# A change to a kernel

A Trainium2 kernel in Tile. Each change is traced through the code before it is run; then its result is given, and at the end why.

## The inputs

From the reference program:

~~~python
D_MODEL = 1024
BATCH = 1
SEQ = 512
DEPTH = 1
MLA_HEADS = 4
QK_NOPE = 128
QK_ROPE = 64
V_HEAD = 128
Q_LORA = 256
KV_LORA = 256
QK_HEAD = QK_NOPE + QK_ROPE
MLA_WIDTH = MLA_HEADS * V_HEAD
HG_HEADS = 4
HG_DK = 128
HG_DV = 128
HG_FDIM = HG_HEADS * HG_DK
HG_WIDTH = HG_HEADS * HG_DV
CHUNK = 64
D_MIX = MLA_WIDTH + HG_WIDTH
D_FF = -(-8 * D_MODEL // (3 * 256)) * 256
PLE_DIM = 256
ROPE_THETA = 10000.0
EPS = 1e-6
Q_BLOCK = 128
IN_SIZES = (Q_LORA, KV_LORA, QK_ROPE, HG_FDIM, HG_FDIM, HG_FDIM, HG_WIDTH, HG_WIDTH)
D_IN = sum(IN_SIZES)
IN_SPLITS = tuple(int(v) for v in np.cumsum(IN_SIZES)[:-1])
CHUNK_2 = 128
RET_HEADS = 4
RET_DK = 128
RET_DV = 256
RET_QK_W = RET_HEADS * RET_DK
RET_V_W = RET_HEADS * RET_DV
SGU_GROUPS = 4
SGU_W = 1024
SGU_GW = SGU_W // SGU_GROUPS
D_FF_2 = 2816
CONV_W = 3
ROPE_BASE = 10000.0
IN_SPLITS_2 = (RET_QK_W, RET_QK_W, RET_V_W, RET_V_W, SGU_W, SGU_W, D_MODEL, D_MODEL)
IN_W = sum(IN_SPLITS_2)
_drawn_inputs = setup_inputs
def setup_inputs(seed=0):
    out = dict(first_inputs(seed))
    for name, value in second_inputs(seed + 1).items():
        if name != "x":
            out[name + "_2"] = value
    return out
def setup_inputs(seed=0):
    import zlib
    import numpy as np
    out = dict(_drawn_inputs(seed))
    spreads = {}
    factors = {'g_qa': 8.0,
     'g_kva': 7.536,
     'g_qn': 8.0,
     'g_kn': 8.0,
     'lb_param': 64.0,
     'g_ple': 200.0,
     'sgu_ln_b_2': 141.113,
     'b_spatial_2': 138.977,
     'conv_b_2': 48.056,
     'g_hgo': 8.0,
     'g_ffn': 6.804,
     'g_pre_mix_2': 12.14,
     'sgu_ln_g_2': 53.878,
     'g_post_mix_2': 35.559,
     'g_pre_ffn_2': 18.945,
     'g_post_ffn_2': 39.094,
     'w_ple_gate': 3.7,
     'ret_decay_logit_2': 8.0}
    for name, (base, spread) in spreads.items():
        noise = np.random.default_rng([zlib.crc32(name.encode()), seed]).standard_normal(out[name].shape)
        drawn = base * np.exp(spread * noise) if base else spread * noise
        out[name] = __import__('jax').numpy.asarray(drawn.astype(out[name].dtype))
    for name, factor in factors.items():
        out[name] = (out[name] * factor).astype(out[name].dtype)
    return out
~~~

## The kernel

This version passes the check below. Parts that the changes do not touch are left out, as marked.

~~~python
from contextlib import ExitStack
import numpy as np
import concourse.bass as bass
import concourse.tile as tile
from concourse import mybir
from concourse.masks import make_identity
F32 = mybir.dt.float32
F32R = mybir.dt.float32r
I32 = mybir.dt.int32
AF = mybir.ActivationFunctionType
ALU = mybir.AluOpType
AX = mybir.AxisListType
S = 512
D = 1024
KD = 8
FF = 2816
KF = 22
EPS = 1e-6
ROPE_BASE = 10000.0
GV = {}
def _col(name, n):
    GV[name] = (sum(w for _, w in GV.values()), n)
# ... lines 23 to 29 left out
NGV = sum(w for _, w in GV.values())
TWO_PI = 2.0 * np.pi
# ... lines 32 to 34 left out
MAGIC = float(1.5 * 2.0**23)
TAPS = None
def _body(ctx, tc, A, out):
    nc = tc.nc
    ACT, DVE, PE, POOL = nc.scalar, nc.vector, nc.tensor, nc.gpsimd
    const = ctx.enter_context(tc.tile_pool(name="const", bufs=1))
    wraw = ctx.enter_context(tc.tile_pool(name="wraw", bufs=4))
    whi = ctx.enter_context(tc.tile_pool(name="whi", bufs=3))
    wlo = ctx.enter_context(tc.tile_pool(name="wlo", bufs=3))
    act = ctx.enter_context(tc.tile_pool(name="act", bufs=NSLOT))
    small = ctx.enter_context(tc.tile_pool(name="small", bufs=6))
    psum = ctx.enter_context(tc.tile_pool(name="psum", bufs=8, space=bass.MemoryType.PSUM))
    cnt = [0]
    def T(dt=F32, name=None):
        cnt[0] += 1
        return act.tile([128, 512], dt, tag="a", name=f"{name or 'a'}_{cnt[0]}")
    def SM(n, tag=None):
        cnt[0] += 1
        return small.tile([128, n], F32, tag=f"s{n}", name=f"s{cnt[0]}")
    def PA():
        cnt[0] += 1
        return psum.tile([128, 512], F32, tag="ps", name=f"ps{cnt[0]}")
    clock = [0.0]
    marks = {}
    def mark(key, lat=0.0):
        marks[key] = clock[0] + lat
    def spend(us):
        clock[0] += us
    def run_streams(gens):
        live = [[g, 0.0, None] for g in gens]
        while live:
            best = None
            for st in live:
                if st[2] is not None:
                    if st[2] not in marks:
                        continue
                    st[1] = max(st[1], marks[st[2]])
                    st[2] = None
                if st[1] <= clock[0]:
                    best = st
                    break
            if best is None:
                ready = [st for st in live if st[2] is None]
                best = min(ready, key=lambda st: st[1])
                clock[0] = best[1]
            try:
                y = next(best[0])
                if isinstance(y, tuple):
                    best[2] = y[1]
                else:
                    best[1] = clock[0] + y
            except StopIteration:
                live.remove(best)
    def go(gen):
        try:
            while True:
                next(gen)
        except StopIteration as e:
            return e.value
    def tap(name, t, n=512):
        if TAPS is not None and name in TAPS:
            nc.sync.dma_start(out=TAPS[name], in_=t)
    def sl(j, n=128):
        return slice(j * n, (j + 1) * n)
    gv = const.tile([128, NGV], F32, name="gv")
    ACT.dma_start(out=gv, in_=A["gv"])
    def G(name, k=0):
        c = GV[name][0] + k
        return gv[:, c:c + 1]
    def GR(name):
        c, n = GV[name]
        return gv[:, c:c + n]
    ident = const.tile([128, 128], F32, name="ident")
    make_identity(nc, ident)
    ones = const.tile([128, 128], F32, name="ones")
    DVE.memset(ones, 1.0)
    blk = const.tile([128, 2], F32, name="blk")
# ... lines 112 to 114 left out
    mhalf = const.tile([128, 32], F32, name="mhalf")
    DVE.memset(mhalf, -0.5)
    def wfetch(src, n=1024):
        cnt[0] += 1
        raw = wraw.tile([128, 1024], F32, tag="wr", name=f"wr{cnt[0]}")
        nc.sync.dma_start(out=raw[:, :n], in_=src)
        return raw, n
    def wsplit(raw, n):
        hi = whi.tile([128, 1024], F32R, tag="wh", name=f"wh{cnt[0]}")
        ACT.copy(hi[:, :n], raw[:, :n])
        lo = wlo.tile([128, 1024], F32R, tag="wl", name=f"wl{cnt[0]}")
        DVE.tensor_tensor(lo[:, :n], raw[:, :n], hi[:, :n].bitcast(F32), ALU.subtract)
        return hi, lo
    def wload(src, n=1024):
        return wsplit(*wfetch(src, n))
    def MM(ps, l, r, start, stop, rate=4, **kw):
        spend(max(ps.shape[-1] * 4.2e-4 * rate, 0.21))
        PE.matmul(ps, l, r, start=start, stop=stop, **kw)
    def TR(ps, src):
        spend(0.11)
        PE.transpose(ps, src, ident)
    def mm3(ps, w, c0, x, first, last):
        wh, wl = w
        xh, xl = x
        MM(ps, wh[:, c0:c0 + 128], xh, first, False, 1)
        MM(ps, wh[:, c0:c0 + 128], xl, False, False, 1)
        MM(ps, wl[:, c0:c0 + 128], xh, False, last, 1)
    def g_fm(src, m, ops, w=None):
        nk = len(ops)
        ps = PA()
        for k0 in range(0, nk, 8):
            kn = min(8, nk - k0)
            w = w or wload(src[m, :, k0 * 128:(k0 + kn) * 128], kn * 128)
            for k in range(kn):
                mm3(ps, w, k * 128, ops[k0 + k], k0 + k == 0, k0 + k == nk - 1)
                if k % 2:
                    yield 0.0
            w = None
        return ps
    def g_tm(src, g, ops):
        nk = len(ops)
        ps = [PA() for _ in range(4)]
        for k0 in range(0, nk, 2):
# ... lines 158 to 167 left out
        return ps
    def gemm_fm(src, m, ops):
        return go(g_fm(src, m, ops))
    def split(src):
        hi = T(F32R, "hi")
        ACT.copy(hi, src)
        lo = T(F32R, "lo")
        DVE.tensor_tensor(lo, src, hi[:].bitcast(F32), ALU.subtract)
        return hi, lo
    def split_g(src, g):
        hi = T(F32R, "hi")
        ACT.activation(hi, src, AF.Identity, scale=g)
        lo = T(F32R, "lo")
        DVE.scalar_tensor_tensor(lo, src, g, hi[:].bitcast(F32), ALU.mult, ALU.subtract)
        return hi, lo
    def colsum(ps, col, stride, sqs, rhs=None):
        for j in range(4):
            for i, s in enumerate(sqs):
                r = rhs[i] if rhs is not None else ones[:, 0:1]
                c = col + j * stride
                MM(ps[:, c:c + 1], s[:, sl(j)], r, i == 0, i == len(sqs) - 1)
    def rsqrt(dst, src, n):
        POOL.tensor_tensor(dst, src, mhalf[:, :n], ALU.pow)
    def bcast(ps, cols):
        for j in range(4):
            MM(ps[:, sl(j)], cols(j), ident, True, True)
    class SumSq:
        def __init__(self):
            self.acc = None
            self.parts = []
        def add(self, sq, last=False):
            if last or self.acc is None and not self.parts:
                self.parts.append(sq)
            else:
                n = T(name="sq")
                POOL.tensor_tensor(n, self.parts[0], sq, ALU.add)
                self.parts[0] = n
    def g_rms_r(parts, n):
        ps = PA()
        colsum(ps, 0, 1, parts)
        v = SM(4)
        DVE.tensor_scalar(v, ps[:, 0:4], 1.0 / n, EPS, ALU.mult, ALU.add)
        r = SM(4)
        rsqrt(r, v, 4)
        yield 2.2
        return r
    def g_rms_pb(parts, n):
        r = yield from g_rms_r(parts, n)
        pb = PA()
        bcast(pb, lambda j: r[:, j:j + 1].to_broadcast([128, 128]))
        return r, pb
    def g_rms_bc(parts, n, res):
        r, pb = yield from g_rms_pb(parts, n)
        rb = T(name="rbc")
        ACT.copy(rb, pb)
        res.append(r)
        res.append(rb)
    def rms_bc(parts, n):
        res = []
        go(g_rms_bc(parts, n, res))
        return res
    def norm_ops(xs, gname):
        ss = SumSq()
        ops = []
        for k, x in enumerate(xs):
            ops.append(split_g(x, G(gname, k)))
            sq = T(name="sq")
            ACT.activation(sq, x, AF.Square)
            ss.add(sq, last=(k == len(xs) - 1))
        return ops, ss.parts
    xs = []
    for k in range(KD):
        x = T(name="x")
        nc.sync.dma_start(out=x, in_=A["xT"][k])
        xs.append(x)
        if k == 0:
            w_first = wfetch(A["w_in_a"][0])
    ops = []
    for k in range(KD):
        ops.append(split_g(xs[k], G("g_mix", k)))
        if k == 0:
            w_first = wsplit(*w_first)
    res1 = []
    def norm_first():
        ss = SumSq()
        for k in range(KD):
            sq = T(name="sq")
            ACT.activation(sq, xs[k], AF.Square)
            ss.add(sq, last=(k == KD - 1))
        yield 5.0
        yield from g_rms_bc(ss.parts, D, res1)
        mark("r1")
    cops = [None] * 4
    csq = [None] * 4
    Z = {}
    hv = [None] * 4
    def z_tile(m):
        ps = yield from g_fm(A["w_in_a"], m, ops, w_first if m == 0 else None)
        yield "need", "r1"
        z = T(name="z")
        DVE.tensor_tensor(z, ps, res1[1], ALU.mult)
        return z
    def silu_(z):
        sg = T(name="sg")
        ACT.activation(sg, z, AF.Sigmoid)
        POOL.tensor_tensor(z, z, sg, ALU.mult)
    def main_a():
        for m in range(4):
            c = yield from z_tile(m)
            sq = T(name="csq")
            ACT.activation(sq, c, AF.Square)
            csq[m] = sq
            cops[m] = split_g(c, G("g_qa", m) if m < 2 else G("g_kva", m - 2))
            mark(f"c{m}", 2.5)
        lbm = const.tile([128, 8], F32, name="lbm")
        lbe = const.tile([128, 16], F32, name="lbe")
        lbs = const.tile([128, 8], F32, name="lbs")
        low = const.tile([128, 8], F32, name="low")
        oml = const.tile([128, 8], F32, name="oml")
        DVE.tensor_tensor(lbm, GR("lb0"), GR("lb1"), ALU.max)
        DVE.tensor_tensor(lbe[:, 0:8], GR("lb0"), lbm, ALU.subtract)
        DVE.tensor_tensor(lbe[:, 8:16], GR("lb1"), lbm, ALU.subtract)
        ACT.activation(lbe, lbe, AF.Exp)
        DVE.tensor_tensor(lbs, lbe[:, 0:8], lbe[:, 8:16], ALU.add)
        DVE.reciprocal(lbs, lbs)
        DVE.tensor_tensor(low, lbe[:, 0:8], lbs, ALU.mult)
        DVE.tensor_scalar(oml, low, -1.0, 1.0, ALU.mult, ALU.add)
        kr = yield from z_tile(4)
        Z["kr"] = kr
        krsq = T(name="krsq")
# ... lines 298 to 300 left out
        ACT.activation(krg, kr, AF.Identity, scale=G("gk_rope"))
        Z["krg"] = krg
        mark("kr", 2.0)
        def hq_tile(h):
            z = yield from z_tile(5 + h)
            silu_(z)
            Z["hq", h] = z
        def hf_tile(h, d):
            z = yield from z_tile(9 + d * 4 + h)
            ACT.activation(z, z, AF.Sigmoid)
            c = d * 4 + h
            DVE.tensor_scalar(z, z, oml[:, c:c + 1], low[:, c:c + 1], ALU.mult, ALU.add)
            Z["hf", d, h] = z
# ... lines 314 to 329 left out
        for h in range(4):
# ... lines 331 to 333 left out
            mark(f"hg{h}", 3.0)
    def rope(src, pr):
        t1 = T(name="t1")
        POOL.tensor_tensor(t1, src, Z["cos"], ALU.mult)
        t2 = T(name="t2")
        DVE.tensor_tensor(t2, pr, Z["sin"], ALU.mult)
        DVE.tensor_tensor(t1, t1, t2, ALU.add)
        return t1
    rc = const.tile([128, 8], F32, name="rc")
    rc2 = const.tile([128, 8], F32, name="rc2")
    st = const.tile([128, 36], F32, name="st")
    ms = const.tile([128, 32], F32, name="ms")
    rqk = const.tile([128, 32], F32, name="rqk")
    sq_ = const.tile([128, 16], F32, name="sq_")
    tk = const.tile([128, 16], F32, name="tk")
    aops = [None] * 8
    def gemm_small(w, c0, xop):
        ps = PA()
        for k in range(2):
            mm3(ps, w, c0 + k * 128, xop[k], k == 0, k == 1)
        return ps
    def mla():
        qn, qsq, qr, qrsq, qrt = [], [], [], [], []
        yield "need", "c0"
        posi = act.tile([128, 512], I32, tag="a", name="posi")
        nc.sync.dma_start(out=posi, in_=A["positions"].to_broadcast([128, 512]))
        invf = const.tile([128, 1], F32, name="invf")
# ... lines 361 to 365 left out
        for shift in (0.25, 0.0):
# ... lines 367 to 380 left out
            rotm = const.tile([128, 128], F32, name="rotm")
# ... lines 382 to 427 left out
        krr = rope(Z["krg"], pr)
        pst = PA()
        for h in range(4):
            colsum(pst, h * 4, 1, [qsq[h], qrsq[h // 2]], [ones[:, 0:1], blk[:, h % 2:h % 2 + 1]])
            yield 0.5
        for h in range(4):
# ... lines 434 to 436 left out
        DVE.tensor_copy(st, pst[:, 0:36])
        for h in range(4):
            DVE.tensor_tensor(ms[:, sl(h, 4)], st[:, sl(h, 4)], rc2[:, 0:4], ALU.mult)
            DVE.tensor_tensor(ms[:, 16 + h * 4:20 + h * 4], st[:, 16 + h * 4:20 + h * 4], rc2[:, 4:8], ALU.mult)
            DVE.tensor_tensor(ms[:, 16 + h * 4:20 + h * 4], ms[:, 16 + h * 4:20 + h * 4], st[:, 32:36], ALU.add)
        DVE.tensor_scalar(ms, ms, 1.0 / 192, EPS, ALU.mult, ALU.add)
        rsqrt(rqk, ms, 32)
        for h in range(4):
            DVE.scalar_tensor_tensor(sq_[:, sl(h, 4)], rqk[:, sl(h, 4)], 192.0 ** -0.5, rc[:, 0:4], ALU.mult, ALU.mult)
            DVE.tensor_tensor(tk[:, sl(h, 4)], rqk[:, 16 + h * 4:20 + h * 4], rc[:, 4:8], ALU.mult)
        wv = wload(A["w_kvv"])
        mv = []
        for j in range(4):
            ps = PA()
            for k in range(2):
                xh, xl = cops[2 + k]
                c = sl(k, 512)
                MM(ps, xh[:, sl(j)], wv[0][:, c], k == 0, False, 1)
                MM(ps, xh[:, sl(j)], wv[1][:, c], False, False, 1)
                MM(ps, xl[:, sl(j)], wv[0][:, c], False, k == 1, 1)
            v = T(name="mv")
            ACT.activation(v, ps, AF.Identity, scale=rc[:, 4 + j:5 + j])
            mv.append(v)
            yield 0.0
        yield 4.0
        kn, kro = [None] * 4, [None] * 2
        for t2 in range(2):
            for h in (2 * t2, 2 * t2 + 1):
                pb = PA()
                bcast(pb, lambda j: tk[:, h * 4 + j:h * 4 + j + 1].to_broadcast([128, 128]))
                t = T(name="kn")
                DVE.tensor_tensor(t, kraw[h], pb, ALU.mult)
                kn[h] = t
            pb = PA()
            rk2 = T(name="rk2")
            for hh in range(2):
                for j in range(4):
                    c = 16 + (2 * t2 + hh) * 4 + j
                    POOL.tensor_copy(rk2[:, j * 128 + hh * 64:j * 128 + hh * 64 + 64], rqk[:, c:c + 1].to_broadcast([128, 64]))
            bcast(pb, lambda j: rk2[:, sl(j)])
            t = T(name="kro")
            DVE.tensor_tensor(t, krr, pb, ALU.mult)
            kro[t2] = t
            yield 0.0
        yield 2.0
        pav = None
        pend = []
        for i in range(17):
            if i < 16:
                h, qt = divmod(i, 4)
                rows = slice(64 * (h % 2), 64 * (h % 2) + 64)
                ps = PA()
                MM(ps, qn[h][:, sl(qt)], kn[h], True, False)
                MM(ps, qr[h // 2][rows, sl(qt)], kro[h // 2][rows, :], False, True)
                mx = SM(1)
                DVE.reduce_max(mx, ps, AX.X)
# ... lines 493 to 503 left out
            if i >= 1:
                h, qt, p = pend.pop(0)
                if qt == 0:
                    pav = PA()
                pt = PA()
                for kt in range(4):
                    TR(pt[:, sl(kt)], p[:, sl(kt)])
                pT = T(name="pT")
                DVE.tensor_copy(pT, pt)
                yield 1.0
                for kt in range(4):
                    MM(pav[:, sl(qt)], mv[kt][:, sl(h)], pT[:, sl(kt)], kt == 0, kt == 3)
                if qt == 3:
                    aops[h] = split(pav)
                yield 0.0
    mk = const.tile([128, 2, 512], I32, name="mk")
    nc.sync.dma_start(out=mk, in_=A["gla_mask"])
    rmask = const.tile([128, 512], F32, name="rmask")
    DVE.memset(rmask, 1.0)
    DVE.memset(rmask[:, 0:512:64], 0.0)
    Abuf = [[T(name=f"Ab{d}{i}") for i in range(2)] for d in range(2)]
    for d in range(2):
        for i in range(2):
            POOL.memset(Abuf[d][i], 0.0)
    def v3(t):
        return t[:].rearrange("p (n c) -> p n c", c=64)
    def gla_prep(h, d):
        f, q = Z["hf", d, h], Z["hq", h]
        k = T(name="gk")
        DVE.tensor_scalar(k, f, -1.0, 1.0, ALU.mult, ALU.add)
# ... lines 534 to 539 left out
        mid, last = (31, 63) if d == 0 else (32, 0)
# ... lines 541 to 545 left out
        ACT.activation(d1, d1, AF.Exp, scale=-1.0)
# ... lines 547 to 557 left out
    def gla():
# ... lines 559 to 561 left out
        yield 8.0
        yield "need", "hv"
        po = None
        for idx, (h, d) in enumerate(seq):
            if idx + 1 < len(seq):
                h2, d2_ = seq[idx + 1]
                yield "need", f"hf{d2_}{h2}"
                preps.append(gla_prep(h2, d2_))
            qi, ki, kd, qe, dec = preps[idx]
            pa = PA()
            for j in range(4):
                MM(pa[:, sl(j)], ki[:, sl(j)], qi[:, sl(j)], True, True)
            Ab = Abuf[d][h % 2]
            DVE.copy_predicated(Ab, mk[:, d, :], pa)
            pk = PA()
            for j in range(4):
                TR(pk[:, sl(j)], kd[:, sl(j)])
            kT = T(name="kT")
            ACT.copy(kT, pk)
            yield 1.5
            order = list(range(8)) if d == 0 else list(range(7, -1, -1))
            Sb = [T(name="S0"), T(name="S1")]
            prev = None
            inter = []
            pkv = None
            for i, n in enumerate(order[:7]):
                if i % 4 == 0:
                    pkv = PA()
                rows = slice(64 * (n % 2), 64 * (n % 2) + 64)
                pr = pkv[:, sl(i % 4)]
                MM(pr, kT[rows, sl(n // 2)], hv[n // 2][rows, sl(h)], True, True)
                cur = Sb[i // 4][:, sl(i % 4)]
                if prev is None:
                    DVE.tensor_copy(cur, pr)
                else:
                    DVE.scalar_tensor_tensor(cur, prev, dec[:, n:n + 1], pr, ALU.mult, ALU.add)
                prev = cur
# ... lines 599 to 617 left out
    def gla_out():
        for h in range(4):
            yield "need", f"o{h}"
            sq, og = Z["o", h]
            r, pb = yield from g_rms_pb([sq], 128)
            DVE.tensor_tensor(og, og, pb, ALU.mult)
            yield "need", f"hg{h}"
            DVE.tensor_tensor(og, og, Z["hg", h], ALU.mult)
            aops[4 + h] = split(og)
    run_streams([norm_first(), mla(), gla_out(), gla(), main_a()])
    def residual(xs, src, ops, gname):
        ss = SumSq()
        nx, nops = [], []
# ... lines 631 to 640 left out
    xs, ops, sqp = residual(xs, A["w_o"], aops, "g_ffn")
    for m in range(KD):
        tap(f"x1_{m}", xs[m])
    hops = []
    def ffn(res):
        for j in range(KF):
# ... lines 647 to 659 left out
            hops.append(split(u))
    def norm_side(parts, key, res, lat=1.0):
        yield lat
        yield from g_rms_bc(parts, D, res)
        mark(key)
    def with_norm(parts, key, main, lat=1.0):
        res = []
        run_streams([norm_side(parts, key, res, lat), main(res)])
        return res
    with_norm(sqp, "ffn", ffn)
    xs, ops, sqp = residual(xs, A["w_down"], hops, "g_ple")
# ... lines 671 to 677 left out
    ss = SumSq()
    nx, nops = [], []
# ... lines 680 to 699 left out
    xs, ops, sqp = nx, nops, ss.parts
    for m in range(KD):
        tap(f"x3_{m}", xs[m])
    lg = const.tile([128, 8], F32, name="lg")
    ta = const.tile([128, 8], F32, name="ta")
    tb = const.tile([128, 8], F32, name="tb")
    td = const.tile([128, 8], F32, name="td")
    DVE.tensor_scalar(ta, GR("logit"), -1.0, None, ALU.mult)
    DVE.tensor_tensor(ta, ta, GR("logit"), ALU.min)
    ACT.activation(ta, ta, AF.Exp)
    DVE.tensor_scalar(tb, ta, 2.0, None, ALU.add)
    DVE.reciprocal(tb, tb)
# ... lines 712 to 716 left out
        DVE.tensor_scalar(tb, tb, 2.0 / i, None, ALU.add)
    DVE.tensor_tensor(tb, tb, ta, ALU.mult)
    DVE.tensor_scalar(lg, GR("logit"), 0.0, None, ALU.min)
    DVE.tensor_tensor(lg, lg, tb, ALU.subtract)
    dc = const.tile([128, 8], F32, name="dc")
    ACT.activation(dc, lg, AF.Exp, scale=128.0)
    rt = const.tile([128, 4, 128], F32, name="rt")
    nc.sync.dma_start(out=rt, in_=A["ret_tab"])
    pc = const.tile([128, 2], F32, name="pc")
    nc.sync.dma_start(out=pc, in_=A["ret_col"])
    zeta = const.tile([128, 8], F32, name="zeta")
    for d in range(2):
        DVE.tensor_scalar(zeta[:, sl(d, 4)], lg[:, sl(d, 4)], pc[:, d:d + 1], None, ALU.mult)
    ACT.activation(zeta, zeta, AF.Exp)
    xi = const.tile([128, 8, 128], F32, name="xi")
    dm = const.tile([128, 4, 128], F32, name="dm")
    for h in range(4):
        for d in range(2):
            c = d * 4 + h
            ACT.activation(xi[:, c, :], rt[:, 2 + d, :], AF.Exp, scale=lg[:, c:c + 1])
        DVE.tensor_scalar(dm[:, h, :], rt[:, 0, :], lg[:, h:h + 1], None, ALU.mult)
        DVE.scalar_tensor_tensor(dm[:, h, :], rt[:, 1, :], lg[:, 4 + h:5 + h], dm[:, h, :], ALU.mult, ALU.add)
    ACT.activation(dm, dm, AF.Exp)
    c2 = T(name="c2")
    s2 = T(name="s2")
    nc.sync.dma_start(out=c2, in_=A["rot2_cos"])
    nc.sync.dma_start(out=s2, in_=A["rot2_sin"])
    c2k, s2k = T(name="c2k"), T(name="s2k")
    res2 = []
    def norm_c():
        yield 1.0
        yield from g_rms_bc(sqp, D, res2)
        r2b = res2[1]
        DVE.scalar_tensor_tensor(c2k, c2, 128.0 ** -0.5, r2b, ALU.mult, ALU.mult)
        DVE.scalar_tensor_tensor(s2k, s2, 128.0 ** -0.5, r2b, ALU.mult, ALU.mult)
        DVE.tensor_tensor(c2, c2, r2b, ALU.mult)
        DVE.tensor_tensor(s2, s2, r2b, ALU.mult)
        mark("r2")
    q2, k2 = [None] * 4, [None] * 4
# ... lines 756 to 765 left out
    def main_c():
# ... lines 767 to 786 left out
        def sv_group(g):
            pv = yield from g_tm(A["w_in2_sv"], g, ops)
            for j in range(4):
                t = T(name="sv")
                ACT.activation(t, pv[j], AF.Gelu_apprx_tanh, scale=res2[0][:, j:j + 1])
                DVE.bn_stats(svst[j][:, sl(g, 6)], t)
                sv[j][g] = t
        def g_tile(m):
            ps = yield from g_fm(A["w_in2_g"], m, ops)
            z = T(name="g2")
            DVE.tensor_tensor(z, ps, res2[1], ALU.mult)
            s_ = T(name="g2s")
            ACT.activation(s_, z, AF.Sigmoid)
            POOL.tensor_tensor(z, z, s_, ALU.mult)
            sgt[m] = z
            mark(f"g{m}", 3.5)
# ... lines 803 to 817 left out
        for m in range(KD):
# ... lines 819 to 823 left out
            mark(f"u{m}", 0.0)
    def v4(t):
        return t[:].rearrange("p (n c) -> p n c", c=128)
    def ret():
        for h in range(4):
# ... lines 829 to 831 left out
            for n in range(4):
                MM(pss[:, sl(n)], k2[h][:, sl(n)], q2[h][:, sl(n)], True, True)
            sd = T(name="sd")
            DVE.tensor_tensor(v4(sd), v4(pss), dm[:, h:h + 1, :].to_broadcast([128, 4, 128]), ALU.mult)
            pk = PA()
            for n in range(4):
                TR(pk[:, sl(n)], k2[h][:, sl(n)])
            qx, kzs = [], []
            for d in range(2):
                c = d * 4 + h
                kz = T(name="kz")
                ACT.activation(kz, pk, AF.Identity, scale=zeta[:, c:c + 1])
                kzs.append(kz)
            for d in range(2):
                c = d * 4 + h
                t = T(name="qx")
                POOL.tensor_tensor(v4(t), v4(q2[h]), xi[:, c:c + 1, :].to_broadcast([128, 4, 128]), ALU.mult)
                qx.append(t)
            yield 2.0
            Rs = []
            for d in range(2):
                c = d * 4 + h
                order = [0, 1, 2, 3] if d == 0 else [3, 2, 1, 0]
                Rt = [T(name="R0"), T(name="R1")]
                R = {}
                prev = None
                pkv = None
                for i, n in enumerate(order[:3]):
                    if i % 2 == 0:
                        pkv = PA()
                    pr = pkv[:, sl(i % 2, 256)]
                    MM(pr, kzs[d][:, sl(n)], vh[n], True, True)
                    cur = Rt[i // 2][:, sl(i % 2, 256)]
                    if prev is None:
# ... lines 866 to 902 left out
            Z["on", h] = on
            mark(f"on{h}", 5.5)
    def ret_out():
        for h in range(4):
            yield "need", f"on{h}"
            on = Z["on", h]
            for i in range(2):
                yield "need", f"g{2 * h + i}"
                pt = PA()
                for n in range(4):
                    TR(pt[:, sl(n)], on[n // 2][:, (n % 2) * 256 + i * 128:(n % 2) * 256 + i * 128 + 128])
                y = T(name="y")
                DVE.tensor_tensor(y, pt, sgt[2 * h + i], ALU.mult)
                yops[2 * h + i] = split(y)
                yield 0.0
    def sgu():
        prs = PA()
        MM(prs, ones, wst, True, True)
        rsb = T(name="rsb")
        ACT.copy(rsb, prs)
        yield "need", "sv"
        for m in range(KD):
            yield "need", f"u{m}"
            grp = m // 2
            pm = PA()
            for j in range(4):
                MM(pm[:, sl(j)], sv[j][m // 4][:, sl(m % 4)], wst[:, sl(grp)], True, True)
            tb_ = SM(128)
            DVE.scalar_tensor_tensor(tb_, rsb[:, sl(grp)], G("ln_b", m), bsp[:, sl(grp)], ALU.mult, ALU.add)
            y = T(name="ys")
            DVE.scalar_tensor_tensor(v4(y), v4(pm), G("ln_g", m),
                                     tb_[:].rearrange("p (o c) -> p o c", o=1).to_broadcast([128, 4, 128]),
                                     ALU.mult, ALU.add)
            DVE.tensor_tensor(y, y, ug[m], ALU.mult)
            sops[m] = split(y)
    run_streams([norm_c(), ret(), ret_out(), sgu(), main_c()])
    mrg = []
    for m in range(KD):
        pa = gemm_fm(A["w_in2_ar"], m, ops)
        s_ = T(name="ar")
        DVE.tensor_tensor(s_, pa, res2[1], ALU.mult)
        ACT.activation(s_, s_, AF.Sigmoid)
        py = gemm_fm(A["w_ret_o"], m, yops)
        DVE.tensor_tensor(s_, py, s_, ALU.mult)
        mrg.append(s_)
    mops = []
    for m in range(KD):
        pa = gemm_fm(A["w_in2_as"], m, ops)
        s_ = T(name="as")
        DVE.tensor_tensor(s_, pa, res2[1], ALU.mult)
        ACT.activation(s_, s_, AF.Sigmoid)
        py = gemm_fm(A["w_sgu_o"], m, sops)
        DVE.tensor_tensor(s_, py, s_, ALU.mult)
        DVE.tensor_tensor(s_, s_, mrg[m], ALU.add)
        mops.append(split(s_))
    def post_gemm(src, ops):
        ss = SumSq()
        ys = []
        for m in range(KD):
            ps = gemm_fm(src, m, ops)
            y = T(name="py")
            ACT.copy(y, ps)
            sq = T(name="sq")
            ACT.activation(sq, ps, AF.Square)
            ss.add(sq, last=(m == KD - 1))
            ys.append(y)
        return ys, rms_bc(ss.parts, D)[1]
    ys, pb = post_gemm(A["w_out"], mops)
    nx = []
    for m in range(KD):
        DVE.tensor_tensor(ys[m], ys[m], pb, ALU.mult)
        x = T(name="x")
        DVE.scalar_tensor_tensor(x, ys[m], G("g_post_mix", m), xs[m], ALU.mult, ALU.add)
        nx.append(x)
    xs = nx
    for m in range(KD):
        tap(f"x4_{m}", xs[m])
    ops, sqp = norm_ops(xs, "g_pre_ffn")
    r3, r3b = rms_bc(sqp, D)
    hops = []
    def conv(j):
        ps = gemm_fm(A["w_up2"], j, ops)
        hr = cvp.tile([128, 514], F32, tag="hr", name=f"hr{j}")
        POOL.memset(hr[:, 0:1], 0.0)
        POOL.memset(hr[:, 513:514], 0.0)
        DVE.tensor_tensor(hr[:, 1:513], ps, r3b, ALU.mult)
        t = T(name="cv")
        ACT.activation(t, hr[:, 1:513], AF.Identity, scale=G("cw1", j), bias=G("cb", j))
        DVE.scalar_tensor_tensor(t, hr[:, 0:512], G("cw0", j), t, ALU.mult, ALU.add)
        DVE.scalar_tensor_tensor(t, hr[:, 2:514], G("cw2", j), t, ALU.mult, ALU.add)
        return t
    cvp = ctx.enter_context(tc.tile_pool(name="cvp", bufs=2))
    for j in range(KF):
        a = conv(2 * j)
        ACT.activation(a, a, AF.Gelu_apprx_tanh)
        b = conv(2 * j + 1)
        DVE.tensor_tensor(a, a, b, ALU.mult)
        hops.append(split(a))
    ys, pb = post_gemm(A["w_down2"], hops)
    for m in range(KD):
        DVE.tensor_tensor(ys[m], ys[m], pb, ALU.mult)
        x = T(name="x")
        DVE.scalar_tensor_tensor(x, ys[m], G("g_post_ffn", m), xs[m], ALU.mult, ALU.add)
        nc.sync.dma_start(out=out[m], in_=x)
NSLOT = 69
def _fm(w):
    k, m = w.shape
    return np.ascontiguousarray(w.reshape(k // 128, 128, m // 128, 128).transpose(2, 1, 0, 3)).reshape(m // 128, 128, k)
def _tm(w):
    k, m = w.shape
    return np.ascontiguousarray(w.reshape(k // 128, 128, m // 512, 512).transpose(2, 1, 0, 3)).reshape(m // 512, 128, k * 4)
def _fmp(w, per):
    p = _fm(w)
    n, _, k = p.shape
    return np.ascontiguousarray(p.reshape(n // per, per, 128, k).transpose(0, 2, 1, 3)).reshape(n // per, 128, per * k)
def _vec(v):
    return np.ascontiguousarray(np.asarray(v).reshape(-1, 128).T)
def _pack(i):
    f = np.float32
    i = {k: np.asarray(v) for k, v in i.items()}
    cat = np.concatenate
    A = {}
# ... lines 1025 to 1041 left out
    w = i["w_in_2"]
    A["w_in2_qk"] = _fm(w[:, 0:1024])
    A["w_in2_v"] = _tm(w[:, 1024:2048])
    A["w_in2_g"] = _fm(w[:, 2048:3072])
    A["w_in2_u"] = _fm(w[:, 3072:4096])
    A["w_in2_sv"] = _tm(w[:, 4096:5120])
    A["w_in2_ar"] = _fm(w[:, 5120:6144])
    A["w_in2_as"] = _fm(w[:, 6144:7168])
    A["w_ret_o"] = _fm(i["w_ret_o_2"])
    A["w_sgu_o"] = _fm(i["w_sgu_o_2"])
    A["w_out"] = _fm(i["w_out_2"])
    inter = lambda a: a.reshape(*a.shape[:-1], 2, 22, 128).swapaxes(-3, -2).reshape(a.shape)
    A["w_up2"] = _fm(inter(i["w_up_2"]))
    A["w_down2"] = _fm(i["w_down_2"])
    A["w_spT"] = np.ascontiguousarray(i["w_spatial_2"].transpose(2, 0, 1)).reshape(128, 512)
    A["b_sp"] = i["b_spatial_2"].reshape(1, 512)
    lb = i["lb_param"].reshape(2, 1024)
    gq, gk = i["g_qn"][0], i["g_kn"][0]
    cw = inter(i["conv_w_2"])
    parts = {
        "g_mix": _vec(i["g_mix"]), "g_qa": _vec(i["g_qa"]), "g_kva": _vec(i["g_kva"]),
        "gq_nope": _vec(gq[:128]), "gq_rope": _vec(cat([gq[128:], gq[128:]])),
        "gk_nope": _vec(gk[:128]), "gk_rope": _vec(cat([gk[128:], gk[128:]])),
        "g_hgo": _vec(i["g_hgo"]), "lb0": _vec(lb[0]), "lb1": _vec(lb[1]),
        "g_ffn": _vec(i["g_ffn"]), "g_ple": _vec(i["g_ple"]), "g_pre_mix": _vec(i["g_pre_mix_2"]),
        "ln_g": _vec(i["sgu_ln_g_2"]), "ln_b": _vec(i["sgu_ln_b_2"]), "g_post_mix": _vec(i["g_post_mix_2"]),
        "g_pre_ffn": _vec(i["g_pre_ffn_2"]), "g_post_ffn": _vec(i["g_post_ffn_2"]),
        "cw0": _vec(cw[0]), "cw1": _vec(cw[1]), "cw2": _vec(cw[2]), "cb": _vec(inter(i["conv_b_2"])),
        "logit": np.broadcast_to(i["ret_decay_logit_2"].reshape(1, 8), (128, 8)),
# ... lines 1071 to 1073 left out
    A["inv_freq"] = np.ascontiguousarray(np.tile(fr, 4).reshape(128, 1))
# ... lines 1075 to 1082 left out
    A["rot2_cos"] = np.ascontiguousarray(np.tile(np.cos(ang).T, (2, 1)))
# ... lines 1084 to 1092 left out
    A["ret_tab"] = np.stack([
        np.maximum(a[None, :] - a[:, None], 0), np.maximum(a[:, None] - a[None, :], 0),
        np.tile(a + 1, (128, 1)), np.tile(128 - a, (128, 1))], 1).astype(f)
    A["ret_col"] = np.stack([127 - a, a], 1).astype(f)
    return A
def kernel(**inputs):
    import concourse.bacc as _bacc
    from concourse.bass_utils import run_bass_kernel_spmd as _run
    A = _pack(inputs)
    nc = _bacc.Bacc("TRN2", target_bir_lowering=False, num_devices=1)
    arrays, aps = {}, {}
    for n, a in A.items():
        arrays[f"in_{n}"] = a
        aps[n] = nc.dram_tensor(f"in_{n}", a.shape, mybir.dt.from_np(a.dtype), kind="ExternalInput").ap()
    out = nc.dram_tensor("out_x", (8, 128, 512), F32, kind="ExternalOutput").ap()
    with tile.TileContext(nc) as tc:
        with ExitStack() as ctx:
            _body(ctx, tc, aps, out)
    r = _run(nc, [arrays], core_ids=[0])
    o = r.results[0]["out_x"].reshape(1024, 512)
    return np.ascontiguousarray(o.T)[None]
~~~

## The check

Each version is built for the chip and then run in the instruction-level simulator with its race detector on. The run must end, and the outputs must be finite and agree with the reference within bounds. A version can fail by a data race, a semaphore race, a deadlock, NaN or inf, wrong values, a read of memory that it has not written, or a refusal by the build. The simulator fills memory that was never written with NaN and refuses most reads of bytes that still belong to an earlier tile. Tile gives a tile its slot at its first write; tiles of one tag take their slots in the order in which the code first writes them, while other ready work may be reordered; a deadlock over slots is found when the kernel is built.

## Change 1, to the kernel above

~~~diff
--- before.py
+++ after.py
@@ -39,8 +39,8 @@
     ACT, DVE, PE, POOL = nc.scalar, nc.vector, nc.tensor, nc.gpsimd
     const = ctx.enter_context(tc.tile_pool(name="const", bufs=1))
     wraw = ctx.enter_context(tc.tile_pool(name="wraw", bufs=4))
-    whi = ctx.enter_context(tc.tile_pool(name="whi", bufs=3))
-    wlo = ctx.enter_context(tc.tile_pool(name="wlo", bufs=3))
+    whi = ctx.enter_context(tc.tile_pool(name="whi", bufs=4))
+    wlo = ctx.enter_context(tc.tile_pool(name="wlo", bufs=4))
     act = ctx.enter_context(tc.tile_pool(name="act", bufs=NSLOT))
     small = ctx.enter_context(tc.tile_pool(name="small", bufs=6))
     psum = ctx.enter_context(tc.tile_pool(name="psum", bufs=8, space=bass.MemoryType.PSUM))
@@ -249,21 +249,25 @@
             w_first = wsplit(*w_first)
     res1 = []
     def norm_first():
-        ss = SumSq()
+        sq = []
         for k in range(KD):
-            sq = T(name="sq")
-            ACT.activation(sq, xs[k], AF.Square)
-            ss.add(sq, last=(k == KD - 1))
-        yield 5.0
-        yield from g_rms_bc(ss.parts, D, res1)
-        mark("r1")
+            t = T(name="sq")
+            ACT.activation(t, xs[k], AF.Square)
+            sq.append(t)
+            if k % 2:
+                eng = POOL if k % 4 == 1 else DVE
+                eng.tensor_tensor(sq[k - 1], sq[k - 1], t, ALU.add)
+        POOL.tensor_tensor(sq[0], sq[0], sq[2], ALU.add)
+        DVE.tensor_tensor(sq[4], sq[4], sq[6], ALU.add)
+        yield 11.0
+        yield from g_rms_bc([sq[0], sq[4]], D, res1)
+        mark("r1", 0.5)
     cops = [None] * 4
     csq = [None] * 4
     Z = {}
     hv = [None] * 4
     def z_tile(m):
-        ps = yield from g_fm(A["w_in_a"], m, ops, w_first if m == 0 else None)
-        yield "need", "r1"
+        ps = yield from g_fm(A["w_in_a"], m, ops)
         z = T(name="z")
         DVE.tensor_tensor(z, ps, res1[1], ALU.mult)
         return z
@@ -272,13 +276,21 @@
         ACT.activation(sg, z, AF.Sigmoid)
         POOL.tensor_tensor(z, z, sg, ALU.mult)
     def main_a():
+        pcs = []
         for m in range(4):
-            c = yield from z_tile(m)
-            sq = T(name="csq")
-            ACT.activation(sq, c, AF.Square)
-            csq[m] = sq
-            cops[m] = split_g(c, G("g_qa", m) if m < 2 else G("g_kva", m - 2))
-            mark(f"c{m}", 2.5)
+            ps = yield from g_fm(A["w_in_a"], m, ops, w_first if m == 0 else None)
+            pcs.append(ps)
+            if m < 2:
+                continue
+            yield "need", "r1"
+            for mm in ((0, 1, 2) if m == 2 else (3,)):
+                c = T(name="c")
+                DVE.tensor_tensor(c, pcs[mm], res1[1], ALU.mult)
+                sq = T(name="csq")
+                ACT.activation(sq, c, AF.Square)
+                csq[mm] = sq
+                cops[mm] = split_g(c, G("g_qa", mm) if mm < 2 else G("g_kva", mm - 2))
+                mark(f"c{mm}", 3.0)
         lbm = const.tile([128, 8], F32, name="lbm")
         lbe = const.tile([128, 16], F32, name="lbe")
         lbs = const.tile([128, 8], F32, name="lbs")
@@ -440,7 +452,8 @@
             DVE.tensor_tensor(ms[:, 16 + h * 4:20 + h * 4], st[:, 16 + h * 4:20 + h * 4], rc2[:, 4:8], ALU.mult)
             DVE.tensor_tensor(ms[:, 16 + h * 4:20 + h * 4], ms[:, 16 + h * 4:20 + h * 4], st[:, 32:36], ALU.add)
         DVE.tensor_scalar(ms, ms, 1.0 / 192, EPS, ALU.mult, ALU.add)
-        rsqrt(rqk, ms, 32)
+        rsqrt(rqk[:, 16:32], ms[:, 16:32], 16)
+        rsqrt(rqk[:, 0:16], ms[:, 0:16], 16)
         for h in range(4):
             DVE.scalar_tensor_tensor(sq_[:, sl(h, 4)], rqk[:, sl(h, 4)], 192.0 ** -0.5, rc[:, 0:4], ALU.mult, ALU.mult)
             DVE.tensor_tensor(tk[:, sl(h, 4)], rqk[:, 16 + h * 4:20 + h * 4], rc[:, 4:8], ALU.mult)
@@ -469,10 +482,8 @@
                 kn[h] = t
             pb = PA()
             rk2 = T(name="rk2")
-            for hh in range(2):
-                for j in range(4):
-                    c = 16 + (2 * t2 + hh) * 4 + j
-                    POOL.tensor_copy(rk2[:, j * 128 + hh * 64:j * 128 + hh * 64 + 64], rqk[:, c:c + 1].to_broadcast([128, 64]))
+            DVE.tensor_copy(rk2[:].rearrange("p (j h c) -> p j h c", j=4, h=2),
+                            rqk[:, 16 + t2 * 8:24 + t2 * 8].rearrange("p (h j o) -> p j h o", h=2, o=1).to_broadcast([128, 4, 2, 64]))
             bcast(pb, lambda j: rk2[:, sl(j)])
             t = T(name="kro")
             DVE.tensor_tensor(t, krr, pb, ALU.mult)
@@ -516,9 +527,10 @@
                 if qt == 3:
                     aops[h] = split(pav)
                 yield 0.0
-    mk = const.tile([128, 2, 512], I32, name="mk")
-    nc.sync.dma_start(out=mk, in_=A["gla_mask"])
-    rmask = const.tile([128, 512], F32, name="rmask")
+    mk = [act.tile([128, 512], I32, tag="a", name=f"mk{d}") for d in range(2)]
+    for d in range(2):
+        ACT.dma_start(out=mk[d], in_=A["gla_mask"][:, d, :])
+    rmask = T(name="rmask")
     DVE.memset(rmask, 1.0)
     DVE.memset(rmask[:, 0:512:64], 0.0)
     Abuf = [[T(name=f"Ab{d}{i}") for i in range(2)] for d in range(2)]
@@ -572,13 +584,13 @@
             for j in range(4):
                 MM(pa[:, sl(j)], ki[:, sl(j)], qi[:, sl(j)], True, True)
             Ab = Abuf[d][h % 2]
-            DVE.copy_predicated(Ab, mk[:, d, :], pa)
+            DVE.copy_predicated(Ab, mk[d], pa)
             pk = PA()
             for j in range(4):
                 TR(pk[:, sl(j)], kd[:, sl(j)])
             kT = T(name="kT")
             ACT.copy(kT, pk)
-            yield 1.5
+            yield 2.5
             order = list(range(8)) if d == 0 else list(range(7, -1, -1))
             Sb = [T(name="S0"), T(name="S1")]
             prev = None
@@ -720,7 +732,7 @@
     DVE.tensor_tensor(lg, lg, tb, ALU.subtract)
     dc = const.tile([128, 8], F32, name="dc")
     ACT.activation(dc, lg, AF.Exp, scale=128.0)
-    rt = const.tile([128, 4, 128], F32, name="rt")
+    rt = act.tile([128, 4, 128], F32, tag="a", name="rt")
     nc.sync.dma_start(out=rt, in_=A["ret_tab"])
     pc = const.tile([128, 2], F32, name="pc")
     nc.sync.dma_start(out=pc, in_=A["ret_col"])
@@ -728,12 +740,12 @@
     for d in range(2):
         DVE.tensor_scalar(zeta[:, sl(d, 4)], lg[:, sl(d, 4)], pc[:, d:d + 1], None, ALU.mult)
     ACT.activation(zeta, zeta, AF.Exp)
-    xi = const.tile([128, 8, 128], F32, name="xi")
-    dm = const.tile([128, 4, 128], F32, name="dm")
+    xi = [act.tile([128, 4, 128], F32, tag="a", name=f"xi{d}") for d in range(2)]
+    dm = act.tile([128, 4, 128], F32, tag="a", name="dm")
     for h in range(4):
         for d in range(2):
             c = d * 4 + h
-            ACT.activation(xi[:, c, :], rt[:, 2 + d, :], AF.Exp, scale=lg[:, c:c + 1])
+            ACT.activation(xi[d][:, h, :], rt[:, 2 + d, :], AF.Exp, scale=lg[:, c:c + 1])
         DVE.tensor_scalar(dm[:, h, :], rt[:, 0, :], lg[:, h:h + 1], None, ALU.mult)
         DVE.scalar_tensor_tensor(dm[:, h, :], rt[:, 1, :], lg[:, 4 + h:5 + h], dm[:, h, :], ALU.mult, ALU.add)
     ACT.activation(dm, dm, AF.Exp)
@@ -845,9 +857,9 @@
             for d in range(2):
                 c = d * 4 + h
                 t = T(name="qx")
-                POOL.tensor_tensor(v4(t), v4(q2[h]), xi[:, c:c + 1, :].to_broadcast([128, 4, 128]), ALU.mult)
+                POOL.tensor_tensor(v4(t), v4(q2[h]), xi[d][:, h:h + 1, :].to_broadcast([128, 4, 128]), ALU.mult)
                 qx.append(t)
-            yield 2.0
+            yield 3.0
             Rs = []
             for d in range(2):
                 c = d * 4 + h
@@ -916,6 +928,7 @@
                 yops[2 * h + i] = split(y)
                 yield 0.0
     def sgu():
+        yield "need", "v1"
         prs = PA()
         MM(prs, ones, wst, True, True)
         rsb = T(name="rsb")
@@ -955,33 +968,109 @@
         DVE.tensor_tensor(s_, py, s_, ALU.mult)
         DVE.tensor_tensor(s_, s_, mrg[m], ALU.add)
         mops.append(split(s_))
-    def post_gemm(src, ops):
-        ss = SumSq()
-        ys = []
+    def hs(hf):
+        return slice(hf * 256, hf * 256 + 256)
+    def mm_half(ps, w, ops, hf):
+        for k in range(8):
+            wh, wl = w(k)
+            xh, xl = ops[k]
+            MM(ps, wh, xh[:, hs(hf)], k == 0, False, 1)
+            MM(ps, wh, xl[:, hs(hf)], False, False, 1)
+            MM(ps, wl, xh[:, hs(hf)], False, k == 7, 1)
+            if k % 4 == 3:
+                yield 0.0
+    ys = [T(name="py") for _ in range(KD)]
+    nx = [T(name="x") for _ in range(KD)]
+    uops = [(T(F32R, "hi"), T(F32R, "lo")) for _ in range(KD)]
+    r3b = T(name="r3b")
+    ysq = {}
+    up_ps = []
+    NUP = 4
+    def main_d():
+        slabs = []
+        for hf in range(2):
+            parts = None
+            for m in range(KD):
+                if hf == 0:
+                    raw, n = wfetch(A["w_out"][m])
+                    ts = []
+                    for i in range(2):
+                        ts.append(split(raw[:, sl(i, 512)]))
+                    slabs.append(ts)
+                ts = slabs[m]
+                ps = PA()
+                yield from mm_half(ps[:, 0:256], lambda k: tuple(t[:, sl(k % 4)] for t in ts[k // 4]), mops, hf)
+                ACT.copy(ys[m][:, hs(hf)], ps[:, 0:256])
+                sq = T(name="sq")
+                ACT.activation(sq[:, 0:256], ps[:, 0:256], AF.Square)
+                if m == 0:
+                    parts = [sq]
+                elif m < KD - 1:
+                    POOL.tensor_tensor(parts[0][:, 0:256], parts[0][:, 0:256], sq[:, 0:256], ALU.add)
+                else:
+                    parts.append(sq)
+            ysq[hf] = parts
+            mark(f"y{hf}", 1.2)
+        ws = []
+        for hf in range(2):
+            yield "need", f"up{hf}"
+            for j in range(NUP):
+                if hf == 0:
+                    ws.append(wload(A["w_up2"][j]))
+                    up_ps.append(PA())
+                wh, wl = ws[j]
+                yield from mm_half(up_ps[j][:, hs(hf)], lambda k: (wh[:, sl(k)], wl[:, sl(k)]), uops, hf)
+    def half_r(parts):
+        ps = PA()
+        for j in range(2):
+            for i, q in enumerate(parts):
+                MM(ps[:, j:j + 1], q[:, sl(j)], ones[:, 0:1], i == 0, i == len(parts) - 1)
+        v = SM(2)
+        DVE.tensor_scalar(v, ps[:, 0:2], 1.0 / D, EPS, ALU.mult, ALU.add)
+        r = SM(2)
+        rsqrt(r, v, 2)
+        yield 1.8
+        pb = PA()
+        for j in range(2):
+            MM(pb[:, sl(j)], r[:, j:j + 1].to_broadcast([128, 128]), ident, True, True)
+        return pb
+    def chain(hf):
+        yield "need", f"y{hf}"
+        pb = yield from half_r(ysq[hf])
+        c = hs(hf)
+        parts = None
         for m in range(KD):
-            ps = gemm_fm(src, m, ops)
-            y = T(name="py")
-            ACT.copy(y, ps)
+            DVE.tensor_tensor(ys[m][:, c], ys[m][:, c], pb[:, 0:256], ALU.mult)
+            DVE.scalar_tensor_tensor(nx[m][:, c], ys[m][:, c], G("g_post_mix", m), xs[m][:, c], ALU.mult, ALU.add)
+            g = G("g_pre_ffn", m)
+            hi, lo = uops[m]
+            ACT.activation(hi[:, c], nx[m][:, c], AF.Identity, scale=g)
+            DVE.scalar_tensor_tensor(lo[:, c], nx[m][:, c], g, hi[:, c].bitcast(F32), ALU.mult, ALU.subtract)
             sq = T(name="sq")
-            ACT.activation(sq, ps, AF.Square)
-            ss.add(sq, last=(m == KD - 1))
-            ys.append(y)
-        return ys, rms_bc(ss.parts, D)[1]
-    ys, pb = post_gemm(A["w_out"], mops)
-    nx = []
-    for m in range(KD):
-        DVE.tensor_tensor(ys[m], ys[m], pb, ALU.mult)
-        x = T(name="x")
-        DVE.scalar_tensor_tensor(x, ys[m], G("g_post_mix", m), xs[m], ALU.mult, ALU.add)
-        nx.append(x)
+            ACT.activation(sq[:, 0:256], nx[m][:, c], AF.Square)
+            if m == 0:
+                parts = [sq]
+            elif m < KD - 1:
+                POOL.tensor_tensor(parts[0][:, 0:256], parts[0][:, 0:256], sq[:, 0:256], ALU.add)
+            else:
+                parts.append(sq)
+        mark(f"up{hf}", 2.0)
+        yield 10.0
+        pb = yield from half_r(parts)
+        ACT.copy(r3b[:, c], pb[:, 0:256])
+        mark(f"r3{hf}")
+    run_streams([chain(0), chain(1), main_d()])
     xs = nx
     for m in range(KD):
         tap(f"x4_{m}", xs[m])
-    ops, sqp = norm_ops(xs, "g_pre_ffn")
-    r3, r3b = rms_bc(sqp, D)
+    cvp = ctx.enter_context(tc.tile_pool(name="cvp", bufs=2))
     hops = []
+    gpb = [T(name="gpb") for _ in range(2)]
+    for i in range(2):
+        nc.sync.dma_start(out=gpb[i], in_=A["g_post"][:, sl(i, 512)].to_broadcast([128, 512]))
+    xt = [[T(name="xt") for _ in range(2)] for _ in range(4)]
     def conv(j):
-        ps = gemm_fm(A["w_up2"], j, ops)
+        ps = up_ps[j] if j < NUP else gemm_fm(A["w_up2"], j, uops)
         hr = cvp.tile([128, 514], F32, tag="hr", name=f"hr{j}")
         POOL.memset(hr[:, 0:1], 0.0)
         POOL.memset(hr[:, 513:514], 0.0)
@@ -991,20 +1080,61 @@
         DVE.scalar_tensor_tensor(t, hr[:, 0:512], G("cw0", j), t, ALU.mult, ALU.add)
         DVE.scalar_tensor_tensor(t, hr[:, 2:514], G("cw2", j), t, ALU.mult, ALU.add)
         return t
-    cvp = ctx.enter_context(tc.tile_pool(name="cvp", bufs=2))
     for j in range(KF):
         a = conv(2 * j)
         ACT.activation(a, a, AF.Gelu_apprx_tanh)
         b = conv(2 * j + 1)
         DVE.tensor_tensor(a, a, b, ALU.mult)
         hops.append(split(a))
-    ys, pb = post_gemm(A["w_down2"], hops)
-    for m in range(KD):
-        DVE.tensor_tensor(ys[m], ys[m], pb, ALU.mult)
-        x = T(name="x")
-        DVE.scalar_tensor_tensor(x, ys[m], G("g_post_ffn", m), xs[m], ALU.mult, ALU.add)
-        nc.sync.dma_start(out=out[m], in_=x)
-NSLOT = 69
+        if j % 2 and j < 16:
+            jj, i = divmod(j // 2, 2)
+            pt = PA()
+            for m in range(4):
+                TR(pt[:, sl(m)], xs[4 * i + m][:, sl(jj)])
+            ACT.copy(xt[jj][i], pt)
+    ssq = const.tile([128, 8], F32, name="ssq")
+    yg = [[None] * 2 for _ in range(4)]
+    NB = 4
+    for g in range(2):
+        ps = [PA() for _ in range(4)]
+        slabs = []
+        def part(j, w, k0):
+            wh, wl = w
+            for kk in range(2):
+                k = k0 + kk
+                xh, xl = hops[k]
+                c = sl(kk, 512)
+                MM(ps[j], xh[:, sl(j)], wh[:, c], k == 0, False, 1)
+                MM(ps[j], xh[:, sl(j)], wl[:, c], False, False, 1)
+                MM(ps[j], xl[:, sl(j)], wh[:, c], False, k == KF - 1, 1)
+        held = []
+        for sb in range(11):
+            w = wload(A["w_down2"][g, :, sl(sb, 1024)])
+            if sb >= 11 - NB:
+                held.append((w, 2 * sb))
+                continue
+            for j in range(4):
+                part(j, w, 2 * sb)
+        for j in range(4):
+            for w, k0 in held:
+                part(j, w, k0)
+            junk = T(name="junk")
+            c = 2 * j + g
+            ACT.activation(junk, ps[j], AF.Square, accum_out=ssq[:, c:c + 1])
+            y = T(name="yg")
+            DVE.tensor_tensor(y, ps[j], gpb[g], ALU.mult)
+            yg[j][g] = y
+            if g == 1:
+                v = SM(1)
+                DVE.tensor_tensor(v, ssq[:, c - 1:c], ssq[:, c:c + 1], ALU.add)
+                DVE.tensor_scalar(v, v, 1.0 / D, EPS, ALU.mult, ALU.add)
+                r = SM(1)
+                rsqrt(r, v, 1)
+                for i in range(2):
+                    o = T(name="o")
+                    DVE.scalar_tensor_tensor(o, yg[j][i], r[:, 0:1], xt[j][i], ALU.mult, ALU.add)
+                    (nc.sync if i else ACT).dma_start(out=out[j, :, sl(i, 512)], in_=o)
+NSLOT = 70
 def _fm(w):
     k, m = w.shape
     return np.ascontiguousarray(w.reshape(k // 128, 128, m // 128, 128).transpose(2, 1, 0, 3)).reshape(m // 128, 128, k)
@@ -1052,7 +1182,8 @@
     A["w_out"] = _fm(i["w_out_2"])
     inter = lambda a: a.reshape(*a.shape[:-1], 2, 22, 128).swapaxes(-3, -2).reshape(a.shape)
     A["w_up2"] = _fm(inter(i["w_up_2"]))
-    A["w_down2"] = _fm(i["w_down_2"])
+    A["w_down2"] = _tm(i["w_down_2"])
+    A["g_post"] = i["g_post_ffn_2"].reshape(1, 1024)
     A["w_spT"] = np.ascontiguousarray(i["w_spatial_2"].transpose(2, 0, 1)).reshape(128, 512)
     A["b_sp"] = i["b_spatial_2"].reshape(1, 512)
     lb = i["lb_param"].reshape(2, 1024)
@@ -1104,10 +1235,9 @@
     for n, a in A.items():
         arrays[f"in_{n}"] = a
         aps[n] = nc.dram_tensor(f"in_{n}", a.shape, mybir.dt.from_np(a.dtype), kind="ExternalInput").ap()
-    out = nc.dram_tensor("out_x", (8, 128, 512), F32, kind="ExternalOutput").ap()
+    out = nc.dram_tensor("out_x", (4, 128, 1024), F32, kind="ExternalOutput").ap()
     with tile.TileContext(nc) as tc:
         with ExitStack() as ctx:
             _body(ctx, tc, aps, out)
     r = _run(nc, [arrays], core_ids=[0])
-    o = r.results[0]["out_x"].reshape(1024, 512)
-    return np.ascontiguousarray(o.T)[None]
+    return r.results[0]["out_x"].reshape(1, 512, 1024)
~~~

### Trace

1. Hunks in order.
- `whi`, `wlo` go from 3 to 4 buffers (4 KiB per partition each).
- `norm_first` squares into eight `sq` tiles and sums them on POOL and DVE.
- `z_tile` loses `yield "need", "r1"`, and `main_a` holds up to three PSUM tiles in `pcs` before that need.
- `rsqrt(rqk...)` is cut into two halves, and `rk2` becomes one DVE copy.
- `mk`, `rmask`, `rt`, `xi`, `dm` move from `const` to tag "a".
- Three yields lengthen, and `sgu` needs "v1".
- `post_gemm` and `norm_ops` give way to `main_d`, `half_r` and `chain` on 256-column halves, with weight slabs in tag "a".
- `conv` uses four ready PSUM tiles.
- The last gemm becomes token-major with `gpb`, `xt`, `ssq`.
- `NSLOT` becomes 70, and the output becomes (4,128,1024).

2. Space. The added pool bytes are 8 KiB (whi, wlo) plus 2 KiB (one slot). Leaving `const` are mk 4, rmask 2, rt 2, xi 4 and dm 2 KiB, 14 in all. The sum shrinks, apart from bytes for `ssq` and tag s2. This closes.

3. `norm_first`: does any sum read an unfinished pair? k=1 adds 1 into 0 on POOL, k=3 adds 3 into 2 on DVE, k=5 adds 5 into 4 on POOL, k=7 adds 7 into 6 on DVE. The closing lines fold 2 into 0 and 6 into 4, so `[sq[0], sq[4]]` covers all eight. Tile orders the cross-engine reads.

4. `main_a` without the need in `z_tile`: could `res1[1]` be missing for m=4? `yield "need", "r1"` runs at m=2, before any multiply, and the mark stays in `marks`. At m=2 `(0, 1, 2)` are evacuated, at m=3 `(3,)`. Every `cops` and `csq` entry is filled before its mark.

5. `rk2` copy: the old column was 16 + (2·t2+hh)·4 + j, written at j·128 + hh·64. The new view takes 16+t2·8 as (h j), read as p j h o, to the destination order (j h c). For t2=1, hh=1, j=2 both give 30. The operands are SBUF on VectorE, and the values agree.

6. Moved tables. `mk[d]` is loaded from `A["gla_mask"][:, d, :]` and read by `copy_predicated`. `xi[d][:, h, :]` replaces column d·4+h, and the write and read use the same pair. Parts of `gla` and `ret` are left out, and nothing is guessed there.

7. Phase D, slots of tag "a". Which tiles live? `xs` are 8, and `xs[m][:, c]` is still read by `chain(1)`. `mops` are 16, read until hf=1, m=7. `ys` are 8, each holding both halves. `slabs` keep two `split` results of two tiles per m, so 32, because hf=1 reads `slabs[m]` again. `chain(0)` adds `nx` 8 and `uops` 16, all needed by `chain(1)` or later. During hf=0 the count is 8+16+8+32 = 64, plus at most three `sq`, 67 of 70. That much fits.

8. Where does `chain(0)` fall in the emitted order? An MM of 256 columns at rate 1 costs max(0.1075, 0.21) = 0.21, so one m has 24 MMs, 5.04, with yields each 2.52. Put t at `mark("y0", 1.2)`. Main_d goes straight into hf=1, m=0 and yields at t+2.52, when y0 is due. `half_r` emits four MMs (0.84) to t+3.36 and yields 1.8, due at t+5.16. Main_d yields next at t+5.88, after k=7 of m=0. `chain(0)` then emits two broadcasts (0.43) and its whole m loop without a yield, to t+6.31, and `yield 10.0` makes it due at t+16.31.

9. Main_d continues: m=1 yields at t+8.83 and t+11.35, m=2 at t+13.87 and t+16.39. At t+16.39 `chain(0)` is due and comes first in the list. Its second `half_r(parts)` calls `PA()` and emits matmuls on `parts` here, after the matmuls of m=2 and before those of m=3.

10. Can the loop of `chain(0)` get its slots? By the m=2 matmuls, slabs 0, 1 and 2 can be released, 12 tiles. Remaining: 8 + 16 + 8 + 20 = 52, so 18 slots are free. First writes per m are `nx`, `hi`, `lo`, `sq`; one `sq` stays as `parts[0]`, and each middle one is freed by its POOL add. After m=0, 4 slots are held; m=1 leaves 7, m=2 10, m=3 13, m=4 16 (peak 17). At m=5 `nx` takes 17, `hi` 18, and `lo` finds no slot. At m=6 the need is 21 + 2 = 23; at m=7, 24 + 2 = 26. Both exceed 18.

11. Could slab 3 be freed by PE running ahead? The matmuls of hf=1, m=3 read only `mops` and `slabs[3]`, so their inputs are ready. But their `ps = PA()` is of tag "ps", and the earlier `PA()` of the second `half_r` has to be first written before it. That first write is `MM(ps[:, j:j + 1], q[:, sl(j)], ...)` with q = `parts[0]`, which carries the POOL adds of m=1 to 6. Those adds need the `sq` of m=6, which sits behind the `lo` of m=5 in tag "a". So `lo` of m=5 waits for slab 3, slab 3 waits for the m=3 matmuls, these wait for the `half_r` tile in PSUM, and that waits for `parts[0]`. The ring is closed.

12. Is some tile of the 52 releasable sooner? `xs`: `chain(1)` waits for "y1", after all of hf=1. `ys`: the same stream, and main_d still writes their second half. `mops`: the m=3 to 7 matmuls. Slabs 3 to 7: only those matmuls. `ysq[0]` was not counted. None is available, and `NSLOT = 70` cannot give 75.

13. The rest, briefly. `part` takes k = 2·sb + kk, and start and stop fall at k = 0 and 21, since held slabs 7 to 10 come last for each j. `w_down2` packed by `_tm` gives [2,128,11264], and `sl(sb, 1024)` covers 11 slabs. `xt` is filled for j = 1,3,…,15, eight pairs. Each `ssq` column is written by `accum_out` before its sum. The four `up_ps` start two halves of one bank, but PE runs in order, and half 0 is complete before half 1 clears the bits; the Trainium skill's PSUM page says `first_mm` clears bits, not data, and no later matmul adds to half 0.

14. Weighing: the arithmetic of the rewritten parts holds. The one fault met is the ring over act slots and PSUM slots in phase D, which the emitted order fixes on every schedule. The forecast is that the build finds a deadlock.

Verdict before the run: it deadlocks (chance of passing: 8 in 100).

### Result

The version deadlocked.

~~~text
DeadlockException: Deadlock detected!
Tile hr2_9758 (needed by I-9759, InstMemset from kernel.py::1075) is waiting for a slot of tag 'hr' of pool 'cvp' (bufs=2); all of that tag's slots are held by hr0_9736, hr1_9745.
Tile wh1497_9789 (needed by I-9790, InstTensorCopy from kernel.py::124) is waiting for a slot of tag 'wh' of pool 'whi' (bufs=4); all of that tag's slots are held by wh1453_9424, wh1467_9521, wh1469_9552, wh1474_9592.
Tile wr1514_9961 (needed by I-9962, InstDMACopy from kernel.py::120) is waiting for a slot of tag 'wr' of pool 'wraw' (bufs=4); all of that tag's slots are held by wr1497_9787, wr1500_9827, wr1505_9871, wr1508_9911.
Tile lo_1359_8797 (needed by I-9187, InstTensorScalarPtr from kernel.py::1048) is waiting for a slot of tag 'a' of pool 'act' (bufs=70); all of that tag's slots are held by hi_1281_8269, hi_1288_8340, hi_1295_8411, hi_1302_8482, hi_1309_8553, hi_1316_8624, hi_1323_8695, hi_1330_8766, hi_1348_8786, hi_1350_8788, hi_1352_8790, hi_1354_8792, hi_1356_8794, hi_1358_8796, hi_1387_8921, hi_1389_8925, hi_1394_8960, hi_1396_8964, hi_1401_8999, hi_1403_9003, hi_1408_9038, hi_1410_9042, hi_1415_9077, hi_1417_9081, lo_1282_8271, lo_1289_8342, lo_1296_8413, lo_1303_8484, lo_1310_8555, lo_1317_8626, lo_1324 [cut]
If the tiles on a line above must be live at the same time, raise bufs= for their tag or give some of them another tag.
  line 1239, in kernel: with tile.TileContext(nc) as tc:
~~~

## Trying a fix

Steps 10 and 11 hold: `lo_1359` of tag 'a' is `lo` of `m = 5`, and holders `hi_1387` to `hi_1417` are slabs 3 to 7 (the list is cut). The second `half_r` of `chain(0)` must be emitted after the hf=1 matmuls, so it should need "y1".

~~~diff
--- before.py
+++ after.py
@@ -1057,4 +1057,5 @@
         mark(f"up{hf}", 2.0)
         yield 10.0
+        yield "need", "y1"
         pb = yield from half_r(parts)
         ACT.copy(r3b[:, c], pb[:, 0:256])
~~~

The loop of `chain(0)` peaks at 26 slots; with slabs 0 to 4 released, 70 - 32 - 12 leaves exactly 26. PSUM then holds five `ps` tiles and `pb`, 6 of 8, and two more matmul groups can still run. "up0" is marked earlier, so `main_d` is not blocked. In the conv phase tag 'a' reaches 70 at j = 21, where the last matmuls free `uops`. A fault hidden later remains the main risk. Chance of passing: 86 in 100.

The patched version passed the check.

The passing run confirms that emitting the second `half_r` of `chain(0)` after "y1" cures the deadlock in the check; the patched version was not run on a chip. The cause's "must be emitted after the hf=1 matmuls" is too strong: by the forecast's count, those of m=0 to 4 suffice. Given up is the overlap of that second `half_r` with hf=1. `chain(1)` needs no mending: "y1" is then past.

## Why change 1 failed

The rule is Tile's, given with the check: slots go at first write, and tiles of one tag are first written in code order, so a stalled PSUM tile holds back every later one. Before the change `post_gemm` kept its weights in `whi` and `wlo`, and `rms_bc` came after all eight gemms. No norm of a later stage stood in front of `w_out` matmuls still to come.

On a chip. The build stops while the instructions are being ordered, so no program exists and nothing reaches a chip.

The trace in hindsight. Steps 7 to 11 decided it. The 52 lasting tiles, the 18 free slots and the stop at `lo` of m=5 recount exactly, and the holders in the message, slabs 3 to 7, bear out the clock of steps 8 and 9. In the patched version one added need, with `NSLOT` and every tile unchanged, was enough.

The 75 in step 12 is the m=6 demand (52 + 23); m=7 would need 78. The PSUM link of step 11 rests on code order, since no line of the printed message names tag `ps`; the pass after reordering supports it. Step 6 left parts of `gla` and `ret` open; the patched version passed with those moves in place.

To carry over. When a change keeps long-lived tiles and new result tiles in one shared tag across interleaved streams, emulate the emission order, add up the live tiles at each first write, and follow what must run before the next one is freed, through PSUM tile order as well.
